# A change to a kernel

A Trainium2 kernel in raw Bass. Each change is traced through the code before it is run; then its result is given, and at the end why.

## The inputs

From the reference program:

~~~python
D_MODEL = 1024
BATCH = 1
SEQ = 256
DEPTH = 1
POOL_WINDOWS = (2, 4, 8, 16)
POOL_GROUPS = 4
POOL_GROUP_DIM = 128
POOL_WIDTH = POOL_GROUPS * POOL_GROUP_DIM
ATTN_HEADS = 8
ATTN_HEAD_DIM = 128
ATTN_WIDTH = ATTN_HEADS * ATTN_HEAD_DIM
KV_DIM = ATTN_HEAD_DIM
IDX_HEADS = 4
IDX_DIM = 64
TOPK_MAX = 256
Q_BLOCK = 128
N_BUCKETS = 32
MAX_DISTANCE = 128
N_MEM = 256
MEM_HEADS = 4
MEM_HEAD_DIM = 128
MEM_WIDTH = MEM_HEADS * MEM_HEAD_DIM
D_FF = -(-8 * D_MODEL // (3 * 256)) * 256
EPS = 1e-6
IN_SPLITS = (POOL_WIDTH, ATTN_WIDTH, KV_DIM, KV_DIM, IDX_HEADS * IDX_DIM, IDX_DIM, IDX_HEADS, D_MODEL, D_MODEL)
IN_WIDTH = sum(IN_SPLITS)
DEPTH_2 = 2
N_A_LAYERS = DEPTH_2 // 2
N_B_LAYERS = DEPTH_2 - N_A_LAYERS
DN_ALPHA = (2.0 * DEPTH_2) ** 0.25
DN_BETA = (8.0 * DEPTH_2) ** -0.25
LN_EPS = 1e-5
FFN_DIM = int(math.ceil(8 * D_MODEL / 3 / 256)) * 256
SGU_HIDDEN = 4 * D_MODEL
SGU_HALF = SGU_HIDDEN // 2
SGU_GROUPS = 8
SGU_GROUP_DIM = SGU_HALF // SGU_GROUPS
def setup_inputs(seed=0):
    out = dict(first_inputs(seed))
    for name, value in second_inputs(seed + 1).items():
        if name != "x":
            out[name + "_2"] = value
    return out
def setup_inputs(seed=0):
    import zlib
    import numpy as np
    out = dict(_drawn_inputs(seed))
    spreads = {}
    factors = {'norm_mix_post': 3.62,
     'pool_scale': 3.472,
     'norm_mem_pre': 4.209,
     'norm_mem_kv': 2.9,
     'norm_mem_post': 4.056,
     'norm_ffn_pre': 3.812,
     'norm_ffn_post': 16.072,
     'rel_table_2': 4.115,
     'sgu_ln_g_2': 8.0,
     'sgu_ln_b_2': 51.23,
     'sgu_b_s_2': 4.786,
     'cmp_b1_2': 24.293}
    for name, (base, spread) in spreads.items():
        noise = np.random.default_rng([zlib.crc32(name.encode()), seed]).standard_normal(out[name].shape)
        drawn = base * np.exp(spread * noise) if base else spread * noise
        out[name] = jnp.asarray(drawn.astype(out[name].dtype))
    for name, factor in factors.items():
        out[name] = (out[name] * factor).astype(out[name].dtype)
    return out
~~~

## The kernel

This version passes the check below. Parts that the changes do not touch are left out, as marked.

~~~python
from contextlib import ExitStack
import numpy as np
import concourse.bass as bass
from concourse import mybir
F32 = mybir.dt.float32
F32R = mybir.dt.float32r
I32 = mybir.dt.int32
ALU = mybir.AluOpType
ACT = mybir.ActivationFunctionType
AX_X = mybir.AxisListType.X
P = 128
D = 1024
S = 256
# ... lines 14 to 17 left out
HEADS1, HEADS2 = 8, 16
NCMP = 15
BIG_NEG = -1e30
TAKEN = -3e38
TOPK = S // 4
EPS1, EPS2 = 1e-6, 1e-5
ALPHA = 4.0 ** 0.25
UNIT = 2048
# ... lines 26 to 42 stand in the diff
        c[:, K_ICNT + 16 * g:K_ICNT + 16 * g + 16] = 1.0 / np.minimum(np.arange(16) + 1, 2 << g)
    for j in range(4):
        c[32 * j:32 * j + 32, K_BLK + j] = 1.0
    for tb in range(2):
        for n in range(NCMP):
            c[:, K_CMASK + 16 * tb + n] = (16 * n + 31 <= t + P * tb)
    return c
def build(nc, A, out):
    ctx = ExitStack()
    with ctx:
# ... lines 53 to 70 left out
        con = sb("con", [P, K_END])
# ... lines 72 to 80 left out
        negmax = sb("negmax", [P, 3, 4])
        rowsum = sb("rowsum", [P, 6, 4])
        factor = sb("factor", [P, 6, 4])
        cmp_stat = sb("cmp_stat", [P, 3, 32])
        big = sb("big", [P, 16384])
# ... lines 86 to 92 stand in the diff
            if len(dims) == 2:
                return a.rearrange("p (a b) -> p a b", b=dims[1])
            if len(dims) == 3:
                return a.rearrange("p (a b c) -> p a b c", b=dims[1], c=dims[2])
            if len(dims) == 4:
                return a.rearrange("p (a b c d) -> p a b c d", b=dims[1], c=dims[2], d=dims[3])
            return a
        def view(ap, *dims):
            return bass.AP(ap.tensor, ap.offset, [list(ap.ap[0])] + [list(d) for d in dims])
        bias1 = carve(0, HEADS1, 384)
        gate = carve(3072, 2, 2, D)
        shifted1 = carve(5120, HEADS1, S)
        q1 = carve(7168, HEADS1, S)
        k1 = carve(9216, S)
        v1 = carve(9472, 2, P)
        prob1 = carve(9728, 3, 384)
        probT1 = carve(10880, 2, 384)
        kidx = carve(9728, 2, S)
        qidx = carve(10240, 2, S)
        score = carve(10752, 384)
# ... lines 113 to 124 left out
        probTm = carve(7680, 2, 512)
        zv = carve(0, 2, 2048)
        zu = carve(4096, 16, S)
        sgu_gb = carve(8192, 2, 2048)
        ws = carve(12288, 8, P)
# ... lines 130 to 136 stand in the diff
        v2 = carve(9216, 2, 2, S)
        kc = carve(10240, 4, 32)
        vc = carve(10368, 4, 4, 64)
        gate2 = carve(11392, 2, 48)
        prob2 = carve(11488, 6, 768)
        probT2b = hidden
        gateT2 = silu[:, 0, :]
        cmp_e = carve(11488, 4, P)
        cmp_f = carve(12000, 16, 60)
        cmp_g = carve(12960, 2, 4, 32)
        cmp_gr = carve(13216, 2, 4, P)
        cmp_w2 = carve(14240, 2, 2, P)
        cmp_x = carve(14752, 2, 256)
        tmpf = tmp[:, :, :].rearrange("p a b -> p (a b)")
        cmp_p = tmpf[:, 0:1024].rearrange("p (x n) -> p x n", n=32)
        cmp_pT = tmpf[:, 1024:2048].rearrange("p (g t) -> p g t", g=4)
        ident_loaded = sem("ident_loaded")
        const_loaded = sem("const_loaded")
        x_loaded = [sem(f"x{tb}_loaded") for tb in range(2)]
        table_loaded = sem("table_loaded")
        rows_stored = sem("rows_stored")
        bias1_loaded = sem("bias1_loaded")
        bias2_loaded = sem("bias2_loaded")
# ... lines 160 to 201 left out
        pool_step = sem("pool_step")
# ... lines 203 to 208 left out
        def rows(w, k0, kt, c0, cols):
            return w[k0 * P:(k0 + kt) * P, c0:c0 + cols].rearrange("(k p) c -> p k c", p=P)
        def unit(w, k0, kt, c0, cols):
            s = len(unit_loads) % RING
            dst = raw[:, s, 0:kt * cols].rearrange("p (k c) -> p k c", k=kt)
            h = kt // 2
            unit_loads.append([(dst[:, 0:h, :], rows(w, k0, h, c0, cols)),
                               (dst[:, h:kt, :], rows(w, k0 + h, h, c0, cols))])
            unit_len.append(kt * cols)
        def columns_256(name, w, c0, n):
            first[name] = len(unit_loads)
            for j in range(n):
                unit(w, 0, KD, c0 + 256 * j, 256)
        def chunks_512(name, w, c0, chunks, kt):
            first[name] = len(unit_loads)
            for c in range(chunks):
                for k0 in range(0, kt, 4):
                    unit(w, k0, 4, c0 + 512 * c, 512)
# ... lines 227 to 288 left out
        def plan(key, bank, split=False, times=1, unit=None):
            use[key] = (bank, fills[bank])
            fills[bank] += times
            if unit is None:
                signal[key] = (bank_full[bank], signals[bank] + 1)
                signals[bank] += times
            else:
                signal[key] = (w_used, unit + 1)
            if split:
                plan_split(key, times)
        def plan_split(key, times=1):
# ... lines 300 to 326 left out
        plan("widx", 5, unit=first["kidx"])
        plan("qidx", 0, unit=first["qidx"])
        plan("kv", 1, unit=first["kv"])
        for j, b in enumerate((2, 3, 4)):
            plan(("dots", j), b)
# ... lines 332 to 342 stand in the diff
        plan_chunks(lambda c, tb: ("pp", c, tb), (4, 0), first["pp"], 1)
        for h in range(HEADS1):
            plan(("L1", h), h % 2)
            plan(("T1", h), 2 + h % 2)
            plan(("O1", h), 4 + h % 2, split=True)
# ... lines 348 to 374 left out
            plan(("mixed", j), (4, 5, 1, 3)[n % 4])
        plan_y("sgu", first["sgo"], 4)
        plan_st("ln1")
        plan_ffn(2)
        plan_st("ln2")
# ... lines 380 to 393 stand in the diff
        plan_ffn(3)
        plan("k2", 4, unit=first["k2"])
        plan(("cgT", 1), 6)
        plan("k2w", 5, unit=first["k2w"])
        plan_st("ln3")
# ... lines 399 to 408 left out
        for i in range(HEADS2 // 2):
# ... lines 410 to 421 left out
        def bank(key):
            return ps[:, use[key][0], :]
        def full(key, i=0):
            s, n = signal[key]
            return s, n + i
        def read(key, i=0):
            b, n = use[key]
            return bank_read[b], n + 1 + i
        def is_full(key):
            return bank_full[use[key][0]], 1
        def is_read(key):
            return bank_read[use[key][0]], 1
# ... lines 434 to 458 left out
        ATT0 = {"self": 0, "mem": HEADS1, "nsa": HEADS1 + 4}
        block = ctx.enter_context(nc.Block())
        @block.sync
        def _(sp):
            for tb in range(2):
                sp.dma_start(res[:, tb, :], A["x"][0, tb * P:tb * P + P, :]).then_inc(x_loaded[tb], 16)
            sp.dma_start(ident, A["shape_consts"][:, K_ID:K_ID + P]).then_inc(ident_loaded, 16)
            def slot_free(u):
                sp.wait_ge(wlo_ready, u - 2)
            def load_up(n, i, half, u, s):
                slot_free(u)
                dst = raw[:, s, :].rearrange("p (k g c) -> p k g c", k=4, g=2)
                for g in range(2):
                    w = SWIGLU[n][g][512 * half:512 * half + 512, bass.ds(FC * i, FC)]
                    sp.dma_start(dst[:, :, g, :], w.rearrange("(k p) c -> p k c", p=P)).then_inc(raw_loaded[s], 16)
            def load_down(n, i, u, s):
                slot_free(u)
                dst = slot_view(s, 2)
                w = SWIGLU[n][2][bass.ds(FC * i, FC), :].rearrange("(k p) c -> p k c", p=P)
                for h in range(2):
                    sp.dma_start(dst[:, h:h + 1, :], w[:, h:h + 1, :]).then_inc(raw_loaded[s], 16)
# ... lines 480 to 487 left out
            while u < UNITS:
                if unit_loads[u] is not None:
                    if u >= RING:
                        slot_free(u)
                    for dst, src in unit_loads[u]:
                        sp.dma_start(dst, src).then_inc(raw_loaded[u % RING], 16)
                    if u == 1:
                        sp.dma_start(con[:, K_ID + P:], A["shape_consts"][:, K_ID + P:]).then_inc(const_loaded, 16)
# ... lines 496 to 514 left out
        def _(pe):
            def room(key):
                b, n = use[key]
                if n:
                    pe.wait_ge(bank_read[b], n)
# ... lines 520 to 546 left out
            def turn_st(name, src, tb, q):
# ... lines 548 to 550 left out
                for k in range(4):
                    mm = pe.transpose(bank(key)[:, k * P:k * P + P],
                                      src[:, tb, (4 * q + k) * P:(4 * q + k + 1) * P], ident)
                mm.then_inc(*is_full(key))
                turned.add(key)
            def transpose_st(name, src, tb, tiles=KD):
                for q in range(tiles // 4):
                    if ("st", name, tb, q) not in turned:
                        turn_st(name, src, tb, q)
# ... lines 560 to 562 left out
            def by_block(parts, st=None, src=None, ahead=None):
                for tb in range(2):
                    if st is not None:
                        transpose_st(st, src, tb)
                    for u, kt, cols, k0, outs, keys, start, stop in parts:
# ... lines 568 to 570 left out
                        for k in range(kt):
                            if (u, k) == (parts[-1][0], kt - 2):
                                if tb == 0 and st is not None:
                                    turn_st(st, src, 1, 0)
# ... lines 575 to 582 left out
                        elif stop and keys[0] != keys[1]:
                            mm.then_inc(*is_full(keys[0]))
# ... lines 585 to 587 left out
            def chunked(u0, chunks, kt, keys, k0=0, c0=0, st=None, src=None, tail=False, waits=None, ahead=None,
# ... lines 589 to 593 left out
                while n < len(todo):
                    pair = (st is not None and n == 0) or (tail and n == len(todo) - 2)
                    if pair:
                        by_block([chunk_part(u0 + n + x, todo[n + x][1], per, keys, c0 + todo[n + x][0], k0, tile)
                                  for x in range(2)], st if n == 0 else None, src,
# ... lines 599 to 602 left out
                    c += c0
# ... lines 604 to 611 left out
                    if last:
                        mms[0].then_inc(*is_full(keys(c, 0)))
# ... lines 614 to 616 left out
            chunked(first["gate0"], 1, KD, lambda c, tb: ("gate", 0, tb), st="mix", src=tmp)
# ... lines 618 to 621 left out
            pe.matmul(bank("rows"), table[:, :], con[:, K_HOT:K_HOT + 512], start=True,
                      stop=True).then_inc(*is_full("rows"))
            room("kidx")
            u = first["kidx"]
            features(u, [(0, bank("kidx")[:, 0:S])]).then_inc(*is_full("kidx"))
# ... lines 627 to 647 left out
            mm.then_inc(*is_full(("dots", 0)))
            for j in range(2):
                room(("dots", 1 + j))
                pe.matmul(bank(("dots", 1 + j)), qidx[:, j, P:2 * P], kidx[:, :, :].rearrange("p a b -> p (a b)"),
                          start=True, stop=True).then_inc(*is_full(("dots", 1 + j)))
            def feature_pairs(name, n, k0=0, st=None):
                for j in range(n):
                    key = (name, j)
# ... lines 656 to 673 stand in the diff
            for j in range(2):
                room(("pool", j))
                for g in (2 * j, 2 * j + 1):
                    src = (winA, winB)[g % 2]
                    mm = pe.matmul(bank(("pool", j))[:, (g % 2) * S:(g % 2 + 1) * S], poolw[:, g, :],
                                   src[:, g, 16:272], start=True, stop=True)
                mm.then_inc(*is_full(("pool", j)))
            chunked(first["gate"] + 4, 1, KD, lambda c, tb: ("gate", c, tb), c0=3)
# ... lines 682 to 684 left out
            for t in range(HEADS1 + 3):
                h = t
                if h < HEADS1:
# ... lines 688 to 693 left out
                    pe.matmul(L[:, P:3 * P], q1[:, h, P:S], k1[:, :], start=True,
                              stop=True).then_inc(*is_full(("L1", h)))
                h = t - 2
                if 0 <= h < HEADS1:
# ... lines 698 to 702 left out
                    mm.then_inc(*is_full(("T1", h)))
                h = t - 3
                if 0 <= h < HEADS1:
# ... lines 706 to 710 left out
                    pe.matmul(O[:, P:S], v1[:, 1, :], pT[:, S:S + P], start=False,
                              stop=True).then_inc(*is_full(("O1", h)))
# ... lines 713 to 717 left out
            chunked(first["out"], 1, KD, lambda c, tb: ("y", "mix", tb, c), st="merged", src=tmp,
                    ahead=lambda: transpose_st("mem", memx, 0))
            transpose_st("mem", memx, 1)
            chunked(first["out"] + 2, 1, KD, lambda c, tb: ("y", "mix", tb, c), c0=1, tail=True)
# ... lines 722 to 726 left out
            for t in range(4 + 3):
                h = t
                if h < 4:
# ... lines 730 to 736 left out
                    mm.then_inc(*is_full(("Lm", h)))
                h = t - 2
                if 0 <= h < 4:
# ... lines 740 to 746 left out
                    mm.then_inc(*is_full(("Tm", h)))
                h = t - 3
                if 0 <= h < 4:
# ... lines 750 to 754 left out
                    mm.then_inc(*is_full(("Om", h)))
# ... lines 756 to 758 left out
            def swiglu(n, name=None, src=None, ahead=None):
# ... lines 760 to 763 left out
                def gate_up(i, base, j, between=None):
                    for half in range(2):
# ... lines 766 to 768 left out
                        for tb, key in enumerate(up):
# ... lines 770 to 775 left out
                            if half == 1 and tb == 0:
                                mm.then_inc(*is_full(up[0]))
# ... lines 778 to 780 left out
                def down_block(w, x_hi, x_lo, tb, start=False, end=False, ahead=None):
                    for h in range(2):
# ... lines 783 to 788 left out
                        if end and (tb, h) != (1, 1):
                            mm.then_inc(*is_full(ykeys[tb][h]))
# ... lines 791 to 800 left out
                def turn(i):
# ... lines 802 to 809 left out
                    mm.then_inc(*is_full(hid))
                def turn_last(tb):
# ... lines 812 to 816 left out
                    mm.then_inc(*is_full(key))
                by_block([(u0 + half, 4, 512, 4 * half, [bank(key) for key in up], up, half == 0, half == 1)
                          for half in range(2)], st=name, src=src)
# ... lines 820 to 844 left out
            chunked(first["sgv"], 1, KD, lambda c, tb: ("sgv", c, tb), st="ln0", src=res)
            pe.wait_ge(ws_masked, 1)
            for j in range(2):
# ... lines 848 to 850 left out
                mm.then_inc(*is_full(("wsT", j)))
            for j in range(2):
                room(("bs", j))
                for q in range(4):
                    v = vec[:, V_BS + 4 * j + q:V_BS + 4 * j + q + 1]
                    mm = pe.matmul(bank(("bs", j))[:, q * P:q * P + P], view(v, (0, P)), ident, start=True, stop=True)
                mm.then_inc(*is_full(("bs", j)))
            chunked(first["sgv"] + 2, 3, KD, lambda c, tb: ("sgv", c, tb), c0=1)
            def mix(j):
# ... lines 860 to 866 left out
                mm.then_inc(*is_full(key))
# ... lines 868 to 876 left out
                for m in MIX_AFTER.get(j, ()):
                    mix(m)
            chunked(first["sgo"], 2, 16, lambda c, tb: ("y", "sgu", tb, c), order=SGO_ORDER,
                    waits=lambda q: pe.wait_ge(um_ready, 2 * q + 2), tail=True,
                    ahead=lambda: turn_st("ln1", res, 0, 0))
# ... lines 882 to 888 stand in the diff
                features(first["cin", slot], [(0, bank(key)[:, 0:S]), (P, bank(key)[:, S:2 * S])]).then_inc(w_used, 1)
            def cmp_hidden(slot):
                pe.wait_ge(cmp_f_ready, 2 * slot + 2)
                key = ("cg", slot)
                room(key)
# ... lines 894 to 901 left out
            def cmp_turn(slot):
                key = ("cgT", slot)
                pe.wait_ge(*read(("cg", slot)))
                room(key)
                for f in range(2):
                    mm = pe.transpose(bank(key)[:, 64 * f:64 * f + 60], cmp_x[0:60, slot, f * P:f * P + P],
# ... lines 908 to 920 stand in the diff
            for f in range(2):
                mm = pe.matmul(bank("kc")[:, 0:P], cmp_w2[:, 0, f, :],
                               cmp_g[:, f, :, :].rearrange("p a b -> p (a b)"), start=f == 0, stop=f == 1)
            mm.then_inc(*is_full("kc"))
            cmp_hidden(1)
# ... lines 926 to 949 left out
            def scores2(i):
# ... lines 951 to 953 left out
                for tb, y in ((0, 0), (1, 1), (1, 0), (0, 1)):
# ... lines 955 to 964 left out
                    if tb:
                        mm.then_inc(*is_full(("L2", h)))
                    elif y == 0:
                        mm.then_inc(even_scored, 1)
                mm.then_inc(*is_full(("L2a", i)))
            def cmp_scores(a):
# ... lines 971 to 974 left out
                for h in range(8 * a, 8 * a + 8):
# ... lines 976 to 981 left out
                    if h % 8 >= 6:
                        mm.then_inc(*is_full(key))
            def cmp_turn_p(a):
# ... lines 985 to 992 left out
                mm.then_inc(*is_full(("Tc", a)))
            def turn2(i):
                for h in (2 * i, 2 * i + 1):
# ... lines 996 to 1004 left out
                    mm.then_inc(*is_full(("T2", h)))
# ... lines 1006 to 1012 left out
                mm.then_inc(*is_full(key))
            def values2(i):
# ... lines 1015 to 1033 left out
                mm.then_inc(*is_full(key))
# ... lines 1035 to 1041 left out
            mm.then_inc(*is_full("vc"))
# ... lines 1043 to 1047 left out
            mm.then_inc(*is_full("g2T"))
# ... lines 1049 to 1063 left out
            for i in range(1, HEADS2 // 2):
                turn2(i)
                if i + 3 < HEADS2 // 2:
# ... lines 1067 to 1077 left out
        def _(act):
# ... lines 1079 to 1084 left out
            def split(u, s, q, n=UNIT):
# ... lines 1086 to 1088 left out
                act.copy(whi[:, s, 0:n], raw[:, s, 0:n]).then_inc(whi_ready, 1)
# ... lines 1090 to 1096 left out
            def st_out(name, tb, tiles=KD, k0=0):
                for q in range(tiles // 4):
                    key = ("st", name, tb, q)
                    act.wait_ge(*full(key))
                    act.copy(st_hi[:, k0 + 4 * q:k0 + 4 * q + 4, tb * P:tb * P + P],
                             bank(key).rearrange("p (k t) -> p k t", k=4)).then_inc(hi_rounded, 1)
            def square(name, src, tb, junk):
                c = SQ[name, tb]
                act.activation(junk, src, ACT.Square, accum_out=sumsq[:, c:c + 1]).then_inc(sumsq_ready, 1)
# ... lines 1106 to 1126 left out
            act.copy(gb[:, 0, 0:512], bank("rows")).then_inc(*is_read("rows"))
            act.wait_ge(*read("rows"))
            act.dma_start(bias_rows[:, :], gb[:, 0, 0:512]).then_inc(rows_stored, 16)
# ... lines 1130 to 1133 left out
            link(act.copy(kidx[0:64, 0, :], bank("kidx")[0:64, 0:S]))
            act.copy(kidx[64:128, 1, :], bank("kidx")[0:64, 0:S]).then_inc(*is_read("kidx"))
# ... lines 1136 to 1140 left out
            act.wait_ge(*full("kv"))
            link(act.copy(k1[:, :], bank("kv")[:, 0:S]))
            act.copy(v1[:, :, :].rearrange("p a b -> p (a b)"), bank("kv")[:, S:2 * S]).then_inc(*is_read("kv"))
            for j in range(4):
                beside(first["q"] + j)
# ... lines 1146 to 1163 stand in the diff
                gate_out(1 + c)
                if c == 1:
                    for j in range(2):
                        act.wait_ge(*full(("pool", j)))
                        for g in (2 * j, 2 * j + 1):
# ... lines 1169 to 1174 left out
            for t in range(HEADS1 + 4):
                h = t - 4
                if 0 <= h < HEADS1:
                    act.wait_ge(*full(("O1", h)))
                    act.copy(st_hi[:, h, :], bank(("O1", h))[:, 0:S]).then_inc(hi_rounded, 1)
                if t < HEADS1:
# ... lines 1181 to 1187 left out
                if 0 <= h < HEADS1:
                    act.wait_ge(*full(("T1", h)))
                    act.copy(probT1[:, h % 2, :], bank(("T1", h))[:, 0:384]).then_inc(*is_read(("T1", h)))
# ... lines 1191 to 1219 left out
            act.copy(km[:, 0:2, :].rearrange("p a b -> p (a b)"), bank(("km", 0))).then_inc(*is_read(("km", 0)))
# ... lines 1221 to 1223 left out
            act.copy(km[:, 2:4, :].rearrange("p a b -> p (a b)"), bank(("km", 1))).then_inc(*is_read(("km", 1)))
            beside(first["vm"])
            beside(first["vm"] + 1)
            for tb in range(2):
                act.wait_ge(*full(("vm", tb)))
                act.copy(vm[:, tb, :], bank(("vm", tb))).then_inc(*is_read(("vm", tb)))
# ... lines 1230 to 1236 left out
            for t in range(4 + 4):
                h = t - 4
                if 0 <= h < 4:
                    act.wait_ge(*full(("Om", h)))
                    act.copy(st_hi[:, 8 + h, :], bank(("Om", h))[:, 0:S]).then_inc(hi_rounded, 1)
# ... lines 1242 to 1249 left out
                if 0 <= h < 4:
                    act.wait_ge(*full(("Tm", h)))
                    act.copy(probTm[:, h % 2, :], bank(("Tm", h))).then_inc(*is_read(("Tm", h)))
# ... lines 1253 to 1257 left out
            def swiglu(n, name=None, between=None):
# ... lines 1259 to 1268 left out
                def hidden_last(tb):
                    key = ("hid_last", n, tb)
                    act.wait_ge(*full(key))
                    act.copy(st_hi[:, 8:10, tb * P:tb * P + P],
                             bank(key)[:, 0:2 * P].rearrange("p (f t) -> p f t", f=2)).then_inc(hi_rounded, 1)
                def hidden_out(i):
                    act.wait_ge(*full(("hid", n), i))
                    act.copy(hid_hi[:, :, :].rearrange("p a b -> p (a b)"), bank(("hid", n))).then_inc(hi_rounded, 1)
# ... lines 1277 to 1316 left out
            for j in range(2):
                act.wait_ge(*full(("wsT", j)))
                act.copy(wsT[:, 4 * j:4 * j + 4, :].rearrange("p a b -> p (a b)"),
                         bank(("wsT", j))).then_inc(*is_read(("wsT", j)))
            for j in range(2):
                act.wait_ge(*full(("bs", j)))
                act.copy(bs_rows[:, 4 * j:4 * j + 4, :].rearrange("p a b -> p (a b)"),
# ... lines 1324 to 1331 left out
            def um_round(n):
                j = SGU_ORDER[n]
                act.wait_ge(u_mixed, n + 1)
                act.copy(st_hi[:, 2 * j:2 * j + 2, :], zu[:, 2 * j:2 * j + 2, :]).then_inc(um_rounded, 1)
# ... lines 1336 to 1357 left out
            def kv_out(name):
                br = int(name[-1] == "w")
                act.wait_ge(*full(name))
                act.copy(v2[:, :, br, :], bank(name).rearrange("p (a b) -> p a b", a=2)).then_inc(*is_read(name))
            def keys_out(name):
                br = int(name[-1] == "w")
                act.wait_ge(*full(name))
                for x in range(2):
                    for y in range(2):
                        mm = act.copy(k2[64 * x:64 * x + 64, y::2, br, :],
# ... lines 1368 to 1374 left out
            def cmp_in(slot):
                key = ("cin", slot)
                act.wait_ge(*full(key))
                src = bank(key).rearrange("p (a m r) -> p a m r", a=2, r=2)
                for half in range(2):
                    for par in range(2):
                        mm = act.copy(cmp_e[64 * par:64 * par + 64, half::2, :], src[64 * half:64 * half + 64, :, :, par])
# ... lines 1382 to 1384 left out
            def cmp_round(slot):
                act.wait_ge(cmp_f_ready, 2 * slot + 1)
                fh = st_hi[:, 8:12, :].rearrange("p a b -> p (a b)")[:, 0:960]
                act.copy(fh, cmp_f[:, :, :].rearrange("p a b -> p (a b)")).then_inc(hi_rounded, 1)
            def cmp_hidden(slot):
                key = ("cg", slot)
                act.wait_ge(*full(key))
                act.copy(cmp_x[0:60, slot, :], bank(key)[0:60, 0:256]).then_inc(*is_read(key))
            def cmp_gelu(slot):
# ... lines 1394 to 1396 left out
                for f in range(2):
                    mm = act.activation(cmp_g[:, f, :, 0:NCMP],
                                        bank(key)[:, 64 * f:64 * f + 60].rearrange("p (g n) -> p g n", g=4),
                                        ACT.Gelu, bias=vec[:, V_B1 + 2 * slot + f:V_B1 + 2 * slot + f + 1])
                mm.then_inc(*is_read(key))
# ... lines 1402 to 1409 stand in the diff
            cmp_hidden(0)
            beside(first["cin", 1])
# ... lines 1412 to 1419 stand in the diff
            beside(first["cw1", 1] + 1)
            cmp_hidden(1)
            swiglu(3)
            warm_up(ACT.Gelu)
            beside(first["k2"])
# ... lines 1425 to 1435 left out
            def exp2(i):
                def part(h, x):
                    b = h % 6
                    lo = (0, P, S, 2 * S)[x]
                    n = (P, P, S, S)[x]
                    return act.activation(prob2[:, b, lo:lo + n], prob2[:, b, lo:lo + n], ACT.Exp,
# ... lines 1442 to 1454 left out
            def cmp_turned(a):
                act.wait_ge(*full(("Tc", a)))
                act.copy(cmp_pT[:, 2 * a:2 * a + 2, :].rearrange("p a b -> p (a b)"),
                         bank(("Tc", a))).then_inc(*is_read(("Tc", a)))
            def turned2(i):
                for h in (2 * i, 2 * i + 1):
                    act.wait_ge(*full(("T2", h)))
                    act.copy(probT2[:, h % 2, :], bank(("T2", h))).then_inc(*is_read(("T2", h)))
            def heads_out(i):
                act.wait_ge(*full(("O2", i)))
                act.copy(st_hi[:, i, :], bank(("O2", i))[:, 0:S]).then_inc(hi_rounded, 1)
            beside(first["g2"])
            act.wait_ge(*full("g2"))
            act.copy(gateT2[0:48, :], bank("g2")[0:48, 0:S]).then_inc(*is_read("g2"))
# ... lines 1469 to 1487 left out
            for i in range(1, HEADS2 // 2):
                heads_out(i - 1)
# ... lines 1490 to 1492 left out
                if i + 3 < HEADS2 // 2:
                    exp2(i + 3)
                if i + 3 == HEADS2 // 2:
                    upto(first["o2"] + 1)
                if i + 2 == HEADS2 // 2:
                    upto(first["o2"] + 2)
            heads_out(HEADS2 // 2 - 1)
# ... lines 1500 to 1503 left out
        def _(dve):
# ... lines 1505 to 1524 left out
            def st_out(name, tb, tiles=KD, k0=0, part=None):
                for q in range(tiles // 4):
# ... lines 1527 to 1530 left out
                    hi, lo = (x[:, k0 + 4 * q:k0 + 4 * q + 4, tb * P:tb * P + P] for x in (st_hi, st_lo))
                    dve.tensor_tensor(lo, bank(key).rearrange("p (k t) -> p k t", k=4), hi.bitcast(F32),
# ... lines 1533 to 1539 left out
            def pre_norm(name, src, dst, tb):
                dve.wait_ge(gb_loaded[1], GB1[name])
                y = root(name, tb)
                for (h, a), (_, o) in zip(halves(src, tb), halves(dst, tb)):
                    dve.scalar_tensor_tensor(o, a, y, gb[:, 1, 512 * h:512 * h + 512], ALU.mult,
                                             ALU.mult).then_inc(xn_ready, 1)
            def post_norm_rms(n, name, tb):
# ... lines 1547 to 1552 left out
                for (h, t), (_, r) in zip(halves(tmp, tb), halves(res, tb)):
                    dve.wait_ge(*read(("y", n, tb, h)))
                    dve.tensor_tensor(r, r, t, ALU.add).then_inc(res_ready, 1)
            def variance(name, tb, parts, eps):
                c = RS[name, tb]
                link(dve.bn_aggr(mv[:, tb, :], stats[:, tb, 0:6 * parts]))
                dve.tensor_scalar(meansq[:, c:c + 1], mv[:, tb, 1:2], eps, None, ALU.add).then_inc(var_ready, 1)
            def add_out(n, tb, h, halved):
# ... lines 1561 to 1563 left out
                dve.scalar_tensor_tensor(tmp[:, tb, 512 * h:512 * h + 512], res[:, tb, 512 * h:512 * h + 512], f * ALPHA,
                                         bank(key), ALU.mult, ALU.add).then_inc(*is_read(key))
# ... lines 1566 to 1571 left out
            def norm_out(n, tb):
# ... lines 1573 to 1578 left out
                for (h, t), (_, r) in zip(halves(tmp, tb), halves(res, tb)):
                    dve.scalar_tensor_tensor(r, t, y, gb[:, 1, 512 * h:512 * h + 512], ALU.mult,
                                             ALU.add).then_inc(res_ready, 1)
# ... lines 1582 to 1619 left out
            for tb in range(2):
                n = P * (tb + 1)
                acc = score[:, 0:P] if tb == 0 else score[:, P:384]
                for h in range(4):
# ... lines 1624 to 1634 left out
                    other = con[:, K_TRI + P:K_TRI + 2 * P] if tb == 0 else con[:, K_TRI:K_TRI + 2 * P]
                    link(dve.tensor_tensor(acc, relu_w[:, 0:n], other if h == 0 else acc, ALU.add))
# ... lines 1637 to 1677 left out
            for t in range(HEADS1 + 4):
                if t < HEADS1:
# ... lines 1680 to 1684 left out
                    link(dve.tensor_tensor_reduce(prob1[:, b, 0:P], L[:, 0:P], bias1[:, t, 0:P], 1.0, -3e38,
                                                  ALU.add, ALU.max, rowmax[:, b, 0:1]))
                    dve.tensor_tensor_reduce(prob1[:, b, P:384], L[:, P:384], bias1[:, t, P:384], 1.0, -3e38,
                                             ALU.add, ALU.max, rowmax[:, b, 1:2]).then_inc(*is_read(("L1", t)))
# ... lines 1689 to 1692 left out
                if 0 <= h < HEADS1:
# ... lines 1694 to 1697 left out
                if 0 <= h < HEADS1:
# ... lines 1699 to 1701 left out
            def merge(c, tb):
# ... lines 1703 to 1709 left out
                dve.tensor_tensor(tmp[:, tb, 512 * c:512 * c + 512], gate[:, 0, tb, 512 * c:512 * c + 512],
                                  g, ALU.add).then_inc(xn_ready, 1)
# ... lines 1712 to 1774 left out
            def swiglu(n):
# ... lines 1776 to 1781 left out
                def hidden_last(tb):
                    key = ("hid_last", n, tb)
                    dve.wait_ge(hi_rounded, split_no[key] + 1)
                    hi, lo = (x[:, 8:10, tb * P:tb * P + P] for x in (st_hi, st_lo))
                    dve.tensor_tensor(lo, bank(key)[:, 0:2 * P].rearrange("p (f t) -> p f t", f=2), hi.bitcast(F32),
# ... lines 1787 to 1826 left out
            def norm_v(tb):
# ... lines 1828 to 1832 left out
                for r in range(2):
                    z = zv[:, tb, 1024 * r:1024 * r + 1024]
                    mm = dve.scalar_tensor_tensor(z, z, y, sgu_gb[:, 1, 1024 * r:1024 * r + 1024], ALU.mult, ALU.add)
                mm.then_inc(zv_ready, 1)
            def um_mix(n):
# ... lines 1838 to 1841 left out
                dve.tensor_tensor(t.rearrange("p (a b) -> p a b", b=P), bank(key).rearrange("p (a b) -> p a b", b=P),
                                  view(bs_rows[:, j, 0:1], (0, 4), (1, P)), ALU.add).then_inc(*is_read(key))
# ... lines 1844 to 1847 left out
            def um_low(n):
                j = SGU_ORDER[n]
                dve.wait_ge(um_rounded, n + 1)
                hi, lo = (x[:, 2 * j:2 * j + 2, :] for x in (st_hi, st_lo))
                dve.tensor_tensor(lo, zu[:, 2 * j:2 * j + 2, :], hi.bitcast(F32), ALU.subtract).then_inc(um_ready, 1)
# ... lines 1853 to 1888 left out
            def cmp_in(slot):
# ... lines 1890 to 1892 left out
                dve.tensor_tensor(view(cmp_f[:, 0, 0:1], (60, 16), (15, 4), (1, 15)),
                                  view(e[:, 0, 0:1], (1, 16), (P, 4), (8, 15)),
                                  view(pe_vec, (1, 16), (0, 4), (0, 15)), ALU.add).then_inc(cmp_f_ready, 1)
# ... lines 1896 to 1907 left out
            for f in range(2):
                mm = dve.tensor_copy(cmp_gr[:, f, :, :].rearrange("p g (j n) -> p g j n", j=4),
                                     view(cmp_g[:, f, 0, 0:1], (32, 4), (0, 4), (1, 32)))
            mm.then_inc(cmp_gr_ready, 1)
            beside(first["k2"])
# ... lines 1913 to 1920 stand in the diff
            beside(first["g2"])
            beside(first["q2"])
            dve.wait_ge(*full("vc"))
            for j in range(4):
                mm = dve.tensor_scalar(vc[:, :, j, :], bank("vc")[:, 0:256].rearrange("p (g d) -> p g d", g=4),
                                       con[:, K_BLK + j:K_BLK + j + 1], None, ALU.mult)
            mm.then_inc(*is_read("vc"))
            def max2(i):
                if i >= 3:
                    dve.wait_ge(*full(("T2b", i - 3)))
                def part(h, tb, L):
                    b, n = h % 6, P * (tb + 1)
# ... lines 1933 to 1939 stand in the diff
                    dve.wait_ge(*full(("L2", h)))
                    part(h, 1, bank(("L2", h))).then_inc(*is_read(("L2", h)))
                dve.wait_ge(*full(("L2a", i)))
                part(2 * i, 0, bank(("L2a", i))[:, 0:S])
                part(2 * i + 1, 0, bank(("L2a", i))[:, S:2 * S]).then_inc(*is_read(("L2a", i)))
            def heads_out(i):
                key = ("O2", i)
                dve.wait_ge(hi_rounded, split_no[key] + 1)
                dve.tensor_tensor(st_lo[:, i, :], bank(key)[:, 0:S], st_hi[:, i, :].bitcast(F32),
                                  ALU.subtract).then_inc(*is_read(key))
            def cmp_in_exp(a):
                part = flat[:, 16 * a:16 * a + 16, 0:16]
                for y in range(2):
# ... lines 1953 to 1962 stand in the diff
                    mm.then_inc(*is_read(key))
                    dve.wait_ge(*read(key))
                link(dve.tensor_reduce(cmp_stat[:, 0, 16 * a:16 * a + 16], part, AX_X, ALU.max))
                dve.tensor_tensor(part, part, view(cmp_stat[:, 0, 16 * a:16 * a + 1], (1, 16), (0, 16)),
                                  ALU.subtract).then_inc(cmp_exp_in, 1)
            def cmp_sum(a):
                dve.wait_ge(cmp_exp_out, a + 1)
                x = slice(16 * a, 16 * a + 16)
                link(dve.tensor_reduce(cmp_stat[:, 1, x], flat[:, x, 0:16], AX_X, ALU.add))
                dve.reciprocal(cmp_stat[:, 2, x], cmp_stat[:, 1, x]).then_inc(cmp_sum_ready, 1)
            def factors2(i):
                for h in (2 * i, 2 * i + 1):
                    b = h % 6
                    dve.wait_ge(exp_ready, HEADS1 + h + 1)
# ... lines 1977 to 1994 left out
            factors2(1)
            max2(2)
            upto(first["o2"])
            turned2(0)
            factors2(2)
# ... lines 2000 to 2011 stand in the diff
                    upto(first["o2"] + 1)
                if i + 2 == HEADS2 // 2:
                    upto(first["o2"] + 2)
            heads_out(HEADS2 // 2 - 1)
            beside(first["o2"])
# ... lines 2017 to 2024 left out
        def _(pool):
# ... lines 2026 to 2030 left out
            def rms_root(name, tb):
                c = RS[name, tb]
                pool.wait_ge(sumsq_ready, SQ[name, tb] + 1)
                link(pool.tensor_scalar(meansq[:, c:c + 1], sumsq[:, SQ[name, tb]:SQ[name, tb] + 1], 1.0 / D, EPS1,
                                        ALU.mult, ALU.add))
# ... lines 2036 to 2053 left out
            def load_row(dst, row, signal):
                pool.dma_start(dst, bass.AP(row.tensor, row.offset, [[0, P], [1, row.shape[-1]]])).then_inc(signal, 16)
# ... lines 2056 to 2059 left out
            pool.dma_start(table[0:32, 0:HEADS1], A["rel_bias_table"]).then_inc(table_loaded, 16)
            pool.dma_start(table[0:32, HEADS1:HEADS1 + HEADS2], A["rel_table_2"]).then_inc(table_loaded, 16)
# ... lines 2062 to 2067 left out
            pool.dma_start(shifted1[:, :, :], bass.AP(bias_rows, 0, [[1, P], [512, HEADS1], [1, S]]))\
                .then_inc(bias1_loaded, 16)
# ... lines 2070 to 2075 left out
            link(pool.tensor_tensor(winA[:, :, 1:272], upad[:, :, 1:272], upad[:, :, 0:271], ALU.add))
            link(pool.tensor_tensor(winB[:, 1:4, 3:272], winA[:, 1:4, 3:272], winA[:, 1:4, 1:270], ALU.add))
            link(pool.tensor_tensor(winA[:, 2:4, 7:272], winB[:, 2:4, 7:272], winB[:, 2:4, 3:268], ALU.add))
            link(pool.tensor_tensor(winB[:, 3, 15:272], winA[:, 3, 15:272], winA[:, 3, 7:264], ALU.add))
            for g in range(4):
                win = (winA, winB)[g % 2]
                link(pool.tensor_tensor(win[:, g, 16:32], win[:, g, 16:32],
                                        con[:, K_ICNT + 16 * g:K_ICNT + 16 * g + 16], ALU.mult))
                link(pool.tensor_scalar(win[:, g, 32:272], win[:, g, 32:272], 1.0 / (2 << g), None, ALU.mult))
                mm = pool.tensor_tensor(win[:, g, 16:272], win[:, g, 16:272], upad[:, g, 16:272], ALU.subtract)
                if g < 3:
# ... lines 2087 to 2096 stand in the diff
            mm.then_inc(bias_masked, 1)
            pool.wait_ge(*read(("O1", HEADS1 - 1)))
            pool.dma_start(memx[:, :, :], A["mem"][0].rearrange("(t p) d -> p t d", p=P)).then_inc(memx_loaded, 16)
            for tb in range(2):
                rms_root("mem", tb)
            prenorm_done("mem")
# ... lines 2103 to 2133 left out
                rms_root("yffn0", tb)
            norm_done(("ffn", 0))
            load_row(gb[:, 0, :], A["ln_g_2"][0, 0], gb_loaded[0])
            layer_norm(("ffn", 1), first["sgv"])
            load_norm(1)
# ... lines 2139 to 2146 stand in the diff
                for dup in range(2):
                    pool.dma_start(cmp_w2[:, slot, :, 64 * dup:64 * dup + 64],
                                   A["cmp_w2_2"][slot].rearrange("(f p) d -> p f d", p=P)).then_inc(cmp_w2_loaded, 16)
            pool.memset(cmp_g[:, :, :, :], 0.0).then_inc(zeros_ready, 1)
            layer_norm(("ffn", 2), first["v2"])
# ... lines 2152 to 2155 left out
            def cmp_weights(a):
# ... lines 2157 to 2160 left out
                fac = view(cmp_stat[:, 2, 16 * a:16 * a + 1], (8, 2), (4, 2), (1, 4))
                link(pool.tensor_tensor(fac, fac, view(gate2[:, 0, 24 * a:24 * a + 1], (12, 2), (48, 2), (3, 4)),
                                        ALU.mult))
                link(pool.tensor_tensor(part, part, view(cmp_stat[:, 2, 16 * a:16 * a + 1], (1, 16), (0, 16)), ALU.mult))
                for tb in range(2):
                    part = view(flat[:, 16 * a + 4 * tb, 0:1], (256, 2), (32, 4), (1, 16))
                    mm = pool.tensor_tensor(part, part, view(con[:, K_CMASK + 16 * tb:K_CMASK + 16 * tb + 1], (0, 2),
# ... lines 2168 to 2171 left out
            for h in range(HEADS2):
# ... lines 2173 to 2188 left out
def _columns(v):
    return np.ascontiguousarray(np.asarray(v).reshape(-1, P).T)
def kernel(**inputs):
# ... lines 2192 to 2194 left out
    arrays = {name: np.ascontiguousarray(inputs[name]) for name in _MATRICES}
    parts = [_columns(inputs["pool_scale"])]
    parts += [_columns(row) for row in np.asarray(inputs["cmp_b1_2"])]
    parts += [_columns(row) for row in np.asarray(inputs["cmp_pe_2"]).reshape(2, 32 * 64)]
    parts += [np.asarray(inputs["sgu_b_s_2"])[0].T]
    arrays["vectors"] = np.ascontiguousarray(np.concatenate(parts, axis=1))
# ... lines 2201 to 2207 left out
~~~

## The check

Each version is built for the chip and then run in the instruction-level simulator with its race detector on. The run must end, and the outputs must be finite and agree with the reference within bounds. A version can fail by a data race, a semaphore race, a deadlock, NaN or inf, wrong values, a read of memory that it has not written, or a refusal by the build. The simulator fills memory that was never written with NaN and refuses most reads of bytes that still belong to an earlier tile.

## Change 1, to the kernel above

~~~diff
--- before.py
+++ after.py
@@ -26,17 +26,16 @@
 RING = 3
 C_POOL, C_Q, C_K, C_QI, C_KI, C_GATE = 0, 512, 1536, 1792, 2048, 2116
 V_PSCALE, V_B1, V_PE, V_BS, V_END = 0, 4, 8, 40, 48
-K_ID, K_HOT, K_TRI, K_ICNT, K_BLK, K_CMASK, K_REV, K_END = 0, 128, 640, 896, 960, 964, 996, 1124
+K_ID, K_HOT, K_TRI, K_ICNT, K_BLK, K_CMASK, K_END = 0, 128, 640, 896, 960, 964, 996
 def shape_constants():
     c = np.zeros((P, K_END), np.float32)
     c[:, K_ID:K_ID + P] = np.eye(P)
-    c[:, K_REV:K_REV + P] = np.eye(P)[::-1]
     dist = np.arange(S)
     nf = np.maximum(dist, 1).astype(np.float32)
     large = 16 + (np.log(nf / np.float32(16)) / np.float32(np.log(8.0)) * np.float32(16)).astype(np.int32)
     bucket = np.where(dist < 16, dist, np.minimum(large, 31))
     for j in range(2 * S):
-        c[bucket[S - 1 - j] if j < S else 32, K_HOT + j] = 1.0
+        c[bucket[j - P + 1] if 0 <= j - P + 1 < S else 32, K_HOT + j] = 1.0
     t = np.arange(P)
     c[:, K_TRI + P:K_TRI + 2 * P] = np.where(t[None, :] <= t[:, None], 0.0, BIG_NEG)
     for g in range(4):
@@ -86,7 +85,6 @@
         ps = ctx.enter_context(nc.psum_tensor("ps", [P, 8, 512], F32))
         bias_rows = nc.dram_tensor("bias_rows", [P, 512], F32)
         ident = con[:, K_ID:K_ID + P]
-        reverse = con[:, K_REV:K_REV + P]
         def carve(start, *dims):
             n = int(np.prod(dims))
             a = big[:, start:start + n]
@@ -130,7 +128,6 @@
         wsT = carve(13312, 8, P)
         bs_rows = carve(14336, 8, P)
         bias2 = carve(0, HEADS2, S)
-        shifted2 = carve(4096, HEADS2, S)
         q2 = carve(4096, HEADS2 // 2, S)
         k2 = carve(6144, 4, 2, S)
         probT2 = carve(8192, 2, 512)
@@ -332,11 +329,7 @@
         for j, b in enumerate((5, 0, 1, 5)):
             plan(("q", j), b, unit=first["q"] + j)
         for j in range(2):
-            plan(("rev1", j), 6 + j)
-        for j in range(2):
             plan(("u", j), j, unit=first["u"] + j)
-        for j in range(2):
-            plan(("rev1", 2 + j), 6 + j)
         for j in range(2):
             plan(("pool", j), 6 + j, split=True)
         plan_chunks(lambda c, tb: ("gate", 1 + c, tb), (4, 0, 2), first["gate"], 2)
@@ -380,14 +373,10 @@
         for j, name in enumerate(("v2", "v2w")):
             plan(name, 2 + j, unit=first[name])
         plan(("cin", 0), 4, unit=first["cin", 0])
-        for j in range(4):
-            plan(("rev2", j), (6, 7, 2, 3)[j])
         plan_split(("cf", 0))
         plan(("cg", 0), 0, unit=first["cw1", 0] + 1)
         plan(("cin", 1), 4, unit=first["cin", 1])
         plan(("cgT", 0), 1)
-        for j in range(4, 8):
-            plan(("rev2", j), (6, 7, 2, 3)[j - 4])
         plan_split(("cf", 1))
         plan("kc", 5)
         plan(("cg", 1), 0, unit=first["cw1", 1] + 1)
@@ -656,18 +645,8 @@
                     room(key)
                     features(first[name] + j, [(0, bank(key)[:, 0:S]), (P, bank(key)[:, S:2 * S])],
                              k0, st if j == 0 else None).then_inc(w_used, 1)
-            def reverse_rows(name, shifted, j):
-                key = (name, j)
-                room(key)
-                pe.matmul(bank(key), reverse, shifted[:, 2 * j:2 * j + 2, :].rearrange("p a b -> p (a b)"),
-                          start=True, stop=True).then_inc(*is_full(key))
             feature_pairs("q", 4)
-            pe.wait_ge(bias1_loaded, 16)
-            reverse_rows("rev1", shifted1, 0)
-            reverse_rows("rev1", shifted1, 1)
             feature_pairs("u", 2)
-            reverse_rows("rev1", shifted1, 2)
-            reverse_rows("rev1", shifted1, 3)
             chunked(first["gate"], 2, KD, lambda c, tb: ("gate", c, tb), c0=1)
             pe.wait_ge(pooled, 1)
             pe.wait_ge(poolw_loaded, 16)
@@ -882,7 +861,6 @@
             swiglu(2, "ln1", res, ahead=lambda: turn_st("ln2", res, 0, 0))
             by_block([(first[name], KD, 256, 0, [bank(name)[:, tb * S:tb * S + S] for tb in range(2)], [name, name],
                        True, True) for name in ("v2", "v2w")], st="ln2", src=res)
-            pe.wait_ge(bias2_loaded, 16)
             def cmp_in(slot):
                 key = ("cin", slot)
                 room(key)
@@ -908,13 +886,9 @@
                                       ident[0:60, 0:60])
                 mm.then_inc(*is_full(key))
             cmp_in(0)
-            for j in range(4):
-                reverse_rows("rev2", shifted2, j)
             cmp_hidden(0)
             cmp_in(1)
             cmp_turn(0)
-            for j in range(4, 8):
-                reverse_rows("rev2", shifted2, j)
             pe.wait_ge(cmp_w2_loaded, 64)
             pe.wait_ge(*read(("cgT", 0)))
             room("kc")
@@ -1146,18 +1120,11 @@
                 act.wait_ge(*full(("q", j)))
                 act.mul(q1[:, 2 * j:2 * j + 2, :].rearrange("p a b -> p (a b)"), bank(("q", j)),
                         float(P) ** -0.5).then_inc(*is_read(("q", j)))
-            def bias_out(key, dst):
-                act.wait_ge(*full(key))
-                act.copy(dst, bank(key).rearrange("p (a b) -> p a b", a=2)).then_inc(*is_read(key))
-            for j in range(2):
-                bias_out(("rev1", j), bias1[:, 2 * j:2 * j + 2, P:384])
             for j in range(2):
                 beside(first["u"] + j)
                 act.wait_ge(*full(("u", j)))
                 act.copy(upad[:, 2 * j:2 * j + 2, 16:272],
                          bank(("u", j)).rearrange("p (a b) -> p a b", a=2)).then_inc(*is_read(("u", j)))
-            for j in range(2, 4):
-                bias_out(("rev1", j), bias1[:, 2 * j:2 * j + 2, P:384])
             for c in range(3):
                 beside(first["gate"] + 2 * c)
                 beside(first["gate"] + 2 * c + 1)
@@ -1402,8 +1369,6 @@
             beside(first["cin", 0])
             cmp_in(0)
             cmp_round(0)
-            for j in range(4):
-                bias_out(("rev2", j), bias2[:, 2 * j:2 * j + 2, :])
             beside(first["cw1", 0])
             beside(first["cw1", 0] + 1)
             warm_up(ACT.Gelu)
@@ -1412,8 +1377,6 @@
             cmp_in(1)
             cmp_gelu(0)
             cmp_round(1)
-            for j in range(4, 8):
-                bias_out(("rev2", j), bias2[:, 2 * j:2 * j + 2, :])
             act.wait_ge(*full("kc"))
             act.copy(kc[:, :, :].rearrange("p a b -> p (a b)"), bank("kc")[:, 0:P]).then_inc(*is_read("kc"))
             beside(first["cw1", 1])
@@ -1913,8 +1876,7 @@
             st_out("ln3", 0, k0=8)
             st_out("ln3", 1, k0=8)
             beside(first["k2w"])
-            for j in range(4, 8):
-                dve.wait_ge(*read(("rev2", j)))
+            dve.wait_ge(bias2_loaded, 16)
             flat = cmp_p[:, :, :]
             link(dve.memset(flat[:, :, 0:16], BIG_NEG))
             link(dve.memset(flat[:, :, 16:32], 0.0))
@@ -1933,7 +1895,7 @@
                     for br in range(2):
                         lo = S * tb + n * br
                         mm = dve.tensor_tensor_reduce(prob2[:, b, lo:lo + n], L[:, n * br:n * br + n],
-                                                      bias2[:, h, S - n:S], -1.0, 3e38, ALU.add, ALU.min,
+                                                      view(bias2[:, h, n - 1:n], (-1, n)), -1.0, 3e38, ALU.add, ALU.min,
                                                       rowmax[:, b, 2 * tb + br:2 * tb + br + 1])
                     return mm
                 for h in (2 * i + 1, 2 * i):
@@ -1953,10 +1915,11 @@
                     key = ("Lc", a, y)
                     dve.wait_ge(*full(key))
                     for tb in range(2):
-                        n, c0 = ((7, P + 31), (NCMP, 31))[tb]
+                        n = (7, NCMP)[tb]
+                        c0 = 16 * n - 16
                         mm = dve.tensor_tensor(view(flat[:, 16 * a + 4 * tb + y, 0:1], (256, 2), (64, 2), (1, n)),
                                                view(bank(key)[:, 32 * tb:32 * tb + 1], (64, 2), (16, 2), (1, n)),
-                                               view(bias2[:, 8 * a + y, c0:c0 + 1], (4 * S, 2), (2 * S, 2), (16, n)),
+                                               view(bias2[:, 8 * a + y, c0:c0 + 1], (4 * S, 2), (2 * S, 2), (-16, n)),
                                                ALU.add)
                         if tb == 0:
                             link(mm)
@@ -2000,12 +1963,12 @@
             max2(3)
             cmp_in_exp(1)
             for i in range(1, HEADS2 // 2):
+                heads_out(i - 1)
                 turned2(i)
                 if i + 3 < HEADS2 // 2:
                     max2(i + 3)
                 if i == 1:
                     cmp_sum(1)
-                heads_out(i - 1)
                 if i + 2 < HEADS2 // 2:
                     factors2(i + 2)
                 if i + 3 == HEADS2 // 2:
@@ -2087,10 +2050,9 @@
                     link(mm)
             mm.then_inc(pooled, 1)
             pool.wait_ge(selected, 1)
-            for j in range(4):
-                pool.wait_ge(*read(("rev1", j)))
-            for lo, src, n in ((0, S, P), (P, P, S)):
-                mm = pool.tensor_tensor(bias1[:, :, lo:lo + n], bias1[:, :, src:src + n],
+            pool.wait_ge(bias1_loaded, 16)
+            for lo, n in ((0, P), (P, S)):
+                mm = pool.tensor_tensor(bias1[:, :, lo:lo + n], view(shifted1[:, 0, n - 1:n], (S, HEADS1), (-1, n)),
                                         view(selmask[:, lo:lo + 1], (0, HEADS1), (1, n)), ALU.add)
                 if lo == 0:
                     link(mm)
@@ -2139,8 +2101,8 @@
             for tb in range(2):
                 var_root("zv", tb)
             pool.wait_ge(um_ready, 8)
-            pool.dma_start(shifted2[:, :, :], bass.AP(bias_rows, HEADS1 * 512,
-                                                      [[1, P], [512, HEADS2], [1, S]])).then_inc(bias2_loaded, 16)
+            pool.dma_start(bias2[:, :, :], bass.AP(bias_rows, HEADS1 * 512,
+                                                   [[1, P], [512, HEADS2], [1, S]])).then_inc(bias2_loaded, 16)
             layer_norm("sgu", first["ffn", 2])
             load_norm(2)
             for slot in range(2):
~~~

### Trace

1. The hunks in order.
- Constants: `K_REV` goes and `K_END` becomes 996. The one-hot at `K_HOT` changes from `bucket[S - 1 - j]` to `bucket[j - P + 1]`.
- `reverse` and `shifted2` go.
- Plan: `rev1` (banks 6, 7) and `rev2` (banks 6, 7, 2, 3) go.
- PE: `reverse_rows` and its calls go, with PE's waits on `bias1_loaded` and `bias2_loaded`.
- ACT: `bias_out` and its copies to `bias1` and `bias2` go.
- DVE: the waits on `read(("rev2", j))` become `bias2_loaded` 16. `max2` and `cmp_in_exp` read `bias2` with negative steps. `heads_out(i - 1)` moves ahead of `turned2(i)`.
- Pool: it waits on `bias1_loaded` and reads `shifted1` backwards into `bias1`. The second bias DMA lands in `bias2` itself.

2. Does the new one-hot give the same distances? Column j of `bias_rows` now stands for distance j-127 for j = 127..382, and elsewhere uses row 32. The load `[[1, P], [512, H], [1, S]]` puts column p+s at [p, s], so the distance is p+s-127, with p+s at most 382.
- Block 1, n = 256: key k reads s = 255-k, giving 128+p-k. k = 0 gives 128+p; k = 255 gives p-127, which is masked for p < 127.
- Block 0, n = 128: s = 127-k gives p-k.
- Formerly row q, column s of the reversed tile held 255-(127-q)-s = 128+q-s, and block 0 used columns 128..255, that is q-k. The values agree.

3. Compressed scores. The new start is 96 for n = 7 and 224 for n = 15, with step -16.
- Block 0: m = 0 gives p+96-127 = p-31. m = 6 reads s = 0. The old column 159+16m gave q-31-16m, the same.
- Block 1: m = 0 gives p+97, m = 14 reads s = 0. The old 31+16m gave q+97-16m, the same.
- The head steps `(4 * S, 2), (2 * S, 2)` are unchanged and reach head 8+1+4+2 = 15. No index leaves the tile.

4. Are the backward operands legal? Each has the partition step in dim 0, taken from `ap.ap[0]`, then at most three element dims. The Trainium skill, in its SBUF page, takes partitions from dim 0 alone and treats later dims as element steps along the partition; it reports a backward step read by VectorE. For the Pool read, `view(shifted1[:, 0, n - 1:n], (S, HEADS1), (-1, n))` stays inside the row: lowest element 0, highest 7*256+255. All operands are fp32 in SBUF, with nothing in PSUM for Pool. No refusal is visible.

5. Constants. `con[:, K_ID + P:]` is copied from `shape_consts[:, K_ID + P:]`; both follow `K_END`, and nothing printed still uses `reverse` or `K_REV`. The array's declaration is left out, but the host fills it in `shape_constants` with width `K_END`.

6. The second bias load. `bias2 = carve(0, HEADS2, S)` is elements 0..4095, the bytes of `zv = carve(0, 2, 2048)`. Does the DMA overwrite live `zv`? It follows `pool.wait_ge(um_ready, 8)`. `um_low(n)` increments `um_ready` after `um_rounded`, which ACT raises after `u_mixed`, which follows the mix product in PSUM. If, as the eight j values of two tiles indicate, all eight mixes are counted, every PE read of `zv` is over. The line defining the mix operand is left out. The DVE readers of `bias2` come after `dve.wait_ge(bias2_loaded, 16)` on the same queue, and the DMA increments by 16 once. `q2` at 4096 no longer meets the second bias tile.

7. PSUM plans. `plan` counts fills and signals by itself, so banks 6, 7, 2, 3 lose whole fill/read pairs: PE's fill, ACT's copy and the waits on `read(("rev..."))` go together. No printed wait still names a removed key.

8. The moved `heads_out(i - 1)` on DVE. At i = 1 it waits for ACT's rounding of O2(0). ACT also begins its trip with `heads_out(i - 1)`, ahead of its later work on T2(i). Would O2(i-1) need DVE's `turned2(i)`? O2(i-1) uses the transposes of pair i-1, which DVE handled in trip i-1 (`turned2(0)` before the loop). PE's `turn2(i)` precedes `scores2(i + 3)`, whose banks need at most `max2(i + 2)`, also earlier. The last `heads_out(7)` stays after the loop. PE's placement of `values2` is partly left out; no cycle shows in the printed lines.

9. The first bias tile. What else lives in `shifted1`? `shifted1 = carve(5120, HEADS1, S)` is 5120..7167. `gate = carve(3072, 2, 2, D)` is 3072..7167, so `gate[:, 1, :, :]` is exactly 5120..7167. These are the same bytes, so the last read of `shifted1` has to come before the first write of `gate[:, 1]`.

10. Who protected this before? PE read `shifted1` in all four `reverse_rows("rev1", ...)`, issued before `chunked(first["gate"], 2, ...)`. By the PSUM page, matmuls start and complete in program order, so ACT's wait on a gate bank's full signal covered those reads. Now PE reads no `shifted1`; the reader is Pool's `tensor_tensor`.

11. Which gate chunks land there? Chunks 0..3 of 512 columns for two blocks fill 2 x 2 x 1024. `merge` reads `gate[:, 0, tb, 512 * c:...]` with two c, so two chunks belong to index 1. Chunk 0 is produced early. With the natural order, chunks 2 and 3 are index 1; with alternation, 1 and 3. In either case chunk 1 or 2, issued in `chunked(first["gate"], 2, ..., c0=1)`, lands on `shifted1`. ACT writes it by `gate_out(1 + c)` at c = 0 or c = 1. The body of `gate_out` is left out.

12. Can that ACT write be ordered after Pool's read? Pool runs `pooled`, then `pool.wait_ge(selected, 1)`, then `pool.wait_ge(bias1_loaded, 16)`, then the two reads, then `bias_masked`. ACT at c = 1 calls `gate_out(2)` before waiting for `("pool", 0)`, and even that follows only `pooled`, raised before the reads. PE's room for gates 1 and 2 (base banks 4 and 0) concerns earlier users: the dots, q and u. A DVE read of the dots precedes `selected` and gives no edge from Pool. The only printed increment after the read is `bias_masked`, and the diff adds no ACT or PE wait on it ahead of the gates. The old version needed none there.

13. Does the selection make it worse in time? Pool must wait for DVE's whole top-k, while ACT waits for PE's gate product, whose own waits are partly left out. An early gate write could also put gate values into `bias1`, and so wrong numbers. The detector objects to the missing order in either timing.

14. `bias1` itself: Pool alone now writes 0..3071, [0:128] from n = 128 and [128:384] from n = 256, all 384 columns, ahead of `bias_masked`. The new destination does not overlap its source, so the in-place hazard is gone.

15. Weighing. The distances, steps, constants and second load close on the printed lines. What stays open is Pool's late read of `shifted1` against ACT's gate write to the same 5120..7167, an order that the removed reversal matmuls used to give. The forecast is a data race there; a hidden wait, such as one inside `gate_out`, is the escape, and wrong values would be the second face of the same fault.

Verdict before the run: it fails with a data race (chance of passing: 20 in 100).

### Result

The version failed with a data race.

~~~text
RaceCondition: Single-core race (core 0)
WRITE(big) without proper synchronization with prior op READ(big) which is Pool instruction #38, but this WRITE is only synchronized with Pool instructions through #18.
Prior Instruction I-9151 :  PL TensorTensor wait:S[bias1_loaded]>=16 out=[dt.float32@big_set:[[16384, 128], [384, 8], [1, 128]]] in=[dt.float32@big_set+5247:[[16384, 128], [256, 8], [-1, 128]], dt.float32@big_set+14920:[[16384, 128], [0, 8], [1, 128]]] op=AluOpType.add  update:S[pool_step]++1
Current Instruction I-6420 : ACT Activation wait:S[bank_full0]>=2 out=[dt.float32@big_set+5120:[[16384, 128], [1, 512]]] in=[dt.float32@ps_set:[[4096, 128], [1, 512]], 0, 1, 0] func=ActivationFunctionType.Sigmoid  update:S[bank_read0]++1
~~~

## Trying a fix

Steps 9 to 12 found this. Pool's read at 5247 is `shifted1` at element 127; ACT's Sigmoid writes `gate[:, 1]` at 5120, synchronized with Pool only through #18, not #38. The repair reads `shifted1` before `selected` and makes `gate_out(2)` wait for it.

~~~diff
--- before.py
+++ after.py
@@ -154,4 +154,5 @@
         rows_stored = sem("rows_stored")
         bias1_loaded = sem("bias1_loaded")
+        bias1_turned = sem("bias1_turned")
         bias2_loaded = sem("bias2_loaded")
         poolw_loaded = sem("poolw_loaded")
@@ -1129,4 +1130,6 @@
                 beside(first["gate"] + 2 * c)
                 beside(first["gate"] + 2 * c + 1)
+                if c == 1:
+                    act.wait_ge(bias1_turned, 1)
                 gate_out(1 + c)
                 if c == 1:
@@ -2050,8 +2053,11 @@
                     link(mm)
             mm.then_inc(pooled, 1)
+            pool.wait_ge(bias1_loaded, 16)
+            pool.tensor_copy(bias1[:, :, P:384],
+                             view(shifted1[:, 0, S - 1:S], (S, HEADS1), (-1, S))).then_inc(bias1_turned, 1)
+            pool.wait_ge(bias1_turned, 1)
             pool.wait_ge(selected, 1)
-            pool.wait_ge(bias1_loaded, 16)
-            for lo, n in ((0, P), (P, S)):
-                mm = pool.tensor_tensor(bias1[:, :, lo:lo + n], view(shifted1[:, 0, n - 1:n], (S, HEADS1), (-1, n)),
+            for lo, src, n in ((0, S, P), (P, P, S)):
+                mm = pool.tensor_tensor(bias1[:, :, lo:lo + n], bias1[:, :, src:src + n],
                                         view(selmask[:, lo:lo + 1], (0, HEADS1), (1, n)), ALU.add)
                 if lo == 0:
~~~

The only read of `shifted1` now ends before `bias1_turned`, which ACT awaits ahead of `gate_out(2)`. Pool reaches the copy after `pooled`, without `selected`, so no printed cycle appears. Columns 128 to 383 hold s = 255-k and columns 256 to 383 serve block 0 with s = 127-k. One more semaphore and an earlier write to `bias1` are small risks. A fault hidden behind this one, chiefly around `bias2` or the moved `heads_out`, is the larger one. Chance of passing: 77 in 100.

The patched version passed the check.

The run confirms that the race is gone and that nothing it hid fails the check; the patched version was not run on a chip. The patch cures the fault: ACT's gate write follows the copy. It makes `gate_out(2)` wait for Pool's window work and copy, and it gives up the direct backward read in the masked add. A wait on `bias_masked`, in the failing version, would also order the write, but behind both masked adds (not run).

## Why change 1 failed

A write that reuses a buffer's bytes has to be ordered after the buffer's last reader. In the kernel before the change that reader was PE's `reverse_rows("rev1", ...)`, ahead of the matmuls of gate chunks 1 to 3. Matmuls complete in program order, as the Trainium skill's PSUM page has it, so the gate bank's full signal covered those reads.

A chip would be exposed too: the skill's overview calls unsynchronized access to the same memory a real hazard, and gate values could enter `bias1` (not run).

The trace in hindsight. The forecast was right, and by the true cause. Step 9 found the shared range, and step 12 decided the case: `gate_out(2)` precedes every printed ACT wait that could follow Pool's read. The distances in step 2, the starts 96 and 224 in step 3 and the ranges in step 9 recount correctly.

One sentence of step 12 is too narrow: `bias_masked` is not the only increment after the read. The message shows the first add raising `pool_step`, and Pool's later load of `memx` raises `memx_loaded`. The race shows that neither orders ACT's write after the read, so the conclusion holds.

Step 11 left the chunk order open; the message's bank and address point to chunk 2. The hidden wait in `gate_out` that step 15 kept open is ruled out by the race. Steps 6 and 8 leaned on lines left out; the patched version, which alters neither place, shows no failure there. Step 14 describes the failing version: the patched one adds the mask in place again, as the kernel before the change did. The wrong values of step 13 come from the same overlap in time, which the new wait excludes.

To carry over. When a buffer's reader moves to another engine and later in time, list every carve over its bytes and ask whether the next writer's wait still follows the new reader; the order may have come only from the removed reader's place in its queue.
